# A change to a kernel

A Trainium2 kernel in Tile. Each change is traced through the code before it is run; then its result is given, and at the end why.

## The inputs

From the reference program:

~~~python
D_MODEL = 1024
BATCH = 1
SEQ = 2048
DEPTH = 1
CHUNK = 64
D_SSM = D_MODEL // 2
SSM_GROUP = 16
N_SSM_GROUPS = D_SSM // SSM_GROUP
SSM_STATE = 64
D_RWKV = D_MODEL // 2
RWKV_HEAD = 64
N_RWKV_HEADS = D_RWKV // RWKV_HEAD
DECAY_LORA = 64
AAA_LORA = 64
GATE_LORA = 128
D_RWKV_IN = 3 * D_RWKV + GATE_LORA + DECAY_LORA + AAA_LORA
D_IN = D_SSM + D_RWKV_IN + 2 * D_MODEL
D_FF = 4 * D_MODEL
RMS_EPS = 1e-6
GN_EPS = 64e-5
L2_EPS = 1e-12
MIN_NEG_REAL = -1e-4
kernel_name = "hybrid_s5_rwkv7_gated_block"
_first_inputs = setup_inputs
_narrow_inputs = setup_inputs
~~~

The reference program's inputs, by name, type and shape:

~~~text
x: float32 [1, 2048, 1024]
norm1_g: float32 [1, 1024]
w_in: float32 [1, 1024, 4352]
lam_re: float32 [1, 32, 64]
lam_im: float32 [1, 32, 64]
log_dt: float32 [1, 32]
b_re: float32 [1, 32, 64, 16]
b_im: float32 [1, 32, 64, 16]
c_re: float32 [1, 32, 16, 64]
c_im: float32 [1, 32, 16, 64]
d_skip: float32 [1, 512]
w_glu: float32 [1, 512, 512]
b_glu: float32 [1, 512]
mu_rwkv: float32 [1, 1792]
w0: float32 [1, 512]
w2: float32 [1, 64, 512]
a0: float32 [1, 512]
a2: float32 [1, 64, 512]
g2: float32 [1, 128, 512]
k_k: float32 [1, 512]
k_a: float32 [1, 512]
r_k: float32 [1, 8, 64]
lnx_g: float32 [1, 512]
lnx_b: float32 [1, 512]
w_branch: float32 [1, 1024, 1024]
w_out: float32 [1, 1024, 1024]
norm2_g: float32 [1, 1024]
w_ff1: float32 [1, 1024, 4096]
w_ff2: float32 [1, 4096, 1024]
norm_f_g: float32 [1024]
~~~

## The kernel

This version passes the check below. Parts that the changes do not touch are left out, as marked.

~~~python
import math
from contextlib import ExitStack
import numpy as np
import concourse.bass as bass
import concourse.tile as tile
from concourse import mybir
from concourse._compat import with_exitstack
F32 = mybir.dt.float32
F32R = mybir.dt.float32r
U32 = mybir.dt.uint32
I32 = mybir.dt.int32
ACTF = mybir.ActivationFunctionType
ALU = mybir.AluOpType
PSUM = bass.MemoryType.PSUM
DRAM = bass.MemoryType.DRAM
S = 2048
DM = 1024
NK = DM // 128
WT = 512
NW = S // WT
KAPPA = math.exp(-0.5)
VEC = ["norm1_g", "mu_rwkv", "norm2_g", "b_glu", "w0", "a0", "k_k", "k_a", "r_k", "lnx_g", "lnx_b"]
VEC_N = {"norm1_g": 8, "mu_rwkv": 14, "norm2_g": 8}
VOFF = {}
# ... lines 25 to 28 left out
NVEC = _o
CST = [("ident", 128), ("r7", 16), ("bo", 128), ("bo64", 128), ("cent", 128), ("msi", 128),
       ("lvl", 320), ("i64", 64), ("rst", 512)]
COFF = {}
# ... lines 33 to 36 left out
NCST = _o
NCST_A = 144
def shape_constants():
    c = np.zeros((128, NCST), np.float32)
    def put(n, a):
        o, w = COFF[n]
        c[:, o:o + w] = a
# ... lines 44 to 58 left out
    put("rst", np.tile((np.arange(128) % 64 != 0).astype(np.float32), 4)[None, :])
    return np.concatenate([c, lv[0].astype(np.float32)], 1)
NCST_T = NCST + 64
def weave(main, *others, ratio=1):
    others = [g for g in others if g is not None]
    for _ in main:
        for _ in range(ratio):
            for g in list(others):
                if next(g, StopIteration) is StopIteration:
                    others.remove(g)
    for g in others:
        for _ in g:
            pass
def robin(*gens):
    gens = [g for g in gens if g is not None]
    live = [g for g in gens if not getattr(g, "side", False)]
    while live:
        for g in list(gens):
            if next(g, StopIteration) is StopIteration:
                gens.remove(g)
                if g in live:
                    live.remove(g)
class Side:
    side = True
    def __init__(self, g):
        self.g = g
    def __next__(self):
        return next(self.g)
    def __iter__(self):
        return self
class Late:
    def __init__(self, n=1):
        self.q, self.n = [], n
    def put(self, f):
        self.q.append(f)
        while len(self.q) > self.n:
            self.q.pop(0)()
    def flush(self):
        while self.q:
            self.q.pop(0)()
def mm3(nc, ps, wh, wl, xh, xl, start, stop):
    nc.tensor.matmul(ps, wh, xl, start=start, stop=False)
    nc.tensor.matmul(ps, wl, xh, start=False, stop=False)
    nc.tensor.matmul(ps, wh, xh, start=False, stop=stop)
class Net:
    pass
def split_const(x, n):
    parts = []
    for i in range(n):
        if i < n - 1:
            m, e = math.frexp(x)
            p = math.ldexp(round(m * 512), e - 9)
        else:
            p = x
        parts.append(p)
        x -= p
    return parts
def rms_scale(nc, pool, K, xt, name, sq):
    ss = pool.tile([128, 1], F32, tag="ss", name=f"ss{name}")
    nc.scalar.activation(sq, xt, ACTF.Square, accum_out=ss)
    rs = pool.tile([128, 1], F32, tag="rs", name=f"rs{name}")
    nc.gpsimd.tensor_scalar(rs, ss, 1.0 / DM, 1e-6, op0=ALU.mult, op1=ALU.add)
    rq = pool.tile([128, 1], F32, tag="rq", name=f"rq{name}")
    nc.gpsimd.tensor_tensor(rq, rs, K.mhalf, op=ALU.pow)
    return rq
def s5_stream(tc, nc, K, io, u_d, z_d, pool, ps):
    NP = 2
    st = pool.tile([128, 32], F32, name="lam")
    nc.sync.dma_start(st, io["lam"])
    ldt = pool.tile([128, 16], F32, name="ldt")
    for e in range(2):
        nc.sync.dma_start(ldt[64 * e:64 * e + 64, :], io["ldt"][e:e + 1, :].partition_broadcast(64))
    bc = pool.tile([128, 4, 16, 16], F32, name="bc")
    nc.sync.dma_start(bc, io["bc"])
    dsk = pool.tile([128, 512], F32, name="dsk")
    nc.sync.dma_start(dsk, io["dsk"].partition_broadcast(128))
    yield
    def t16(n):
        return pool.tile([128, 16], F32, name=n)
    V = nc.vector
# ... lines 139 to 141 left out
    MAGIC = 12582912.0
    en, er, ep, ex = t16("en"), t16("er"), t16("ep"), t16("ex")
    ei = [pool.tile([128, 16], I32, name=f"ei{i}") for i in range(2)]
# ... lines 145 to 148 left out
        V.tensor_scalar(en, en, MAGIC, None, op0=ALU.add)
        V.tensor_scalar(en, en, MAGIC, None, op0=ALU.subtract)
# ... lines 151 to 156 left out
        V.tensor_scalar(ep, ep, 1.0, None, op0=ALU.add)
        V.tensor_scalar(ex, en, -126.0, 127.0, op0=ALU.max, op1=ALU.min)
        V.tensor_tensor(en, en, ex, op=ALU.subtract)
# ... lines 160 to 167 left out
    V.tensor_tensor(al, lr, dt, op=ALU.mult)
    V.tensor_tensor(th, li, dt, op=ALU.mult)
    exp16(mag, al)
    kq, r0 = t16("kq"), t16("r0")
    V.tensor_scalar(kq, th, 1.0 / (2.0 * math.pi), None, op0=ALU.mult)
    V.tensor_scalar(kq, kq, MAGIC, None, op0=ALU.add)
    V.tensor_scalar(kq, kq, MAGIC, None, op0=ALU.subtract)
# ... lines 175 to 185 left out
    PW = pool.tile([128, 2, 9, 16], F32, name="PW")
    PR = pool.tile([128, 2, 9, 16], F32, name="PR")
    A8 = pool.tile([128, 2, 16, 16], F32, name="A8")
    NI = pool.tile([128, 2, 16, 16], F32, name="NI")
# ... lines 190 to 194 left out
    def cmul(orr, oi, ar, ai, br, bi):
        V.tensor_tensor(c1, ai, bi, op=ALU.mult)
        V.tensor_tensor(c2, ai, br, op=ALU.mult)
        V.tensor_tensor(orr, ar, br, op=ALU.mult)
        V.tensor_tensor(oi, ar, bi, op=ALU.mult)
        V.tensor_tensor(orr, orr, c1, op=ALU.subtract)
        V.tensor_tensor(oi, oi, c2, op=ALU.add)
# ... lines 202 to 213 left out
    V.tensor_tensor(den, lr, lr, op=ALU.mult)
    V.tensor_tensor(c1, li, li, op=ALU.mult)
    V.tensor_tensor(den, den, c1, op=ALU.add)
    V.reciprocal(den, den)
    V.tensor_scalar(xm1, PW[:, 0, 1, :], 1.0, None, op0=ALU.subtract)
    V.tensor_tensor(c1, xm1, lr, op=ALU.mult)
    V.tensor_tensor(c2, PW[:, 1, 1, :], li, op=ALU.mult)
    V.tensor_tensor(c1, c1, c2, op=ALU.add)
    V.tensor_tensor(qr, c1, den, op=ALU.mult)
    V.tensor_tensor(c1, PW[:, 1, 1, :], lr, op=ALU.mult)
    V.tensor_tensor(c2, xm1, li, op=ALU.mult)
    V.tensor_tensor(c1, c1, c2, op=ALU.subtract)
    V.tensor_tensor(qi, c1, den, op=ALU.mult)
    bb = pool.tile([128, 2, 16, 16], F32, name="bb")
    t256 = pool.tile([128, 16, 16], F32, tag="tg", name="t256")
# ... lines 229 to 236 left out
    CB = pool.tile([128, 2, NP, 2, 16], F32, name="CB")
    FB = pool.tile([128, 2, NP, 2, 8, 16], F32, name="FB")
    X = pool.tile([128, 2, NP, 257], F32, name="X")
    TZ = pool.tile([128, 8, 2 * NP, 16], F32, name="TZ")
# ... lines 241 to 245 left out
    def s5ps(n):
        return ps.tile([128, 512], F32, tag="s5", name=n)
    def prev_x(c0):
        return X[:, :, :, c0:c0 + 128]
    for q in range(16 // NP):
# ... lines 251 to 253 left out
        ut = pool.tile([128, 2, 8, fw], F32, tag="ut", name=f"ut{q}")
        for hf in range(2):
            nc.sync.dma_start(ut[:, hf], u_d.rearrange("(h c t) f -> h c t f", h=2, t=8)[hf, :, :, f0:f0 + fw])
        G = pool.tile([128, 2, NP, 8, 16], F32, tag="G", name=f"G{q}")
        tg = pool.tile([128, NP, 8, 16], F32, tag="tg", name=f"tg{q}")
        shp = [128, NP, 8, 16]
        def pw(a, i, lo):
            return a[:, i, lo:lo + 8, p0:p0 + NP].rearrange("p t g -> p g t").unsqueeze(3).to_broadcast(shp)
        def mb(a, i):
            return a[:, i, p0:p0 + NP, :].unsqueeze(2).to_broadcast(shp)
        V.tensor_tensor(G[:, 0], pw(PR, 0, 1), mb(bb, 0), op=ALU.mult)
        V.tensor_tensor(tg, pw(PR, 1, 1), mb(bb, 1), op=ALU.mult)
        V.tensor_tensor(G[:, 0], G[:, 0], tg, op=ALU.subtract)
        V.tensor_tensor(G[:, 1], pw(PR, 0, 1), mb(bb, 1), op=ALU.mult)
        V.tensor_tensor(tg, pw(PR, 1, 1), mb(bb, 0), op=ALU.mult)
# ... lines 269 to 273 left out
        F0 = pool.tile([128, 2, NP, 8, 16], F32, tag="F0", name=f"F0{q}")
        V.tensor_tensor(F0[:, 0], pw(PW, 0, 1), mb(bc, 2), op=ALU.mult)
        V.tensor_tensor(tg, pw(PW, 1, 1), mb(bc, 3), op=ALU.mult)
        V.tensor_tensor(F0[:, 0], F0[:, 0], tg, op=ALU.subtract)
        V.tensor_tensor(F0[:, 1], pw(PW, 1, 1), mb(bc, 2), op=ALU.mult)
        V.tensor_tensor(tg, pw(PW, 0, 1), mb(bc, 3), op=ALU.mult)
# ... lines 280 to 292 left out
        E = pool.tile([128, 2, NP, 128], F32, tag="E", name=f"E{q}")
# ... lines 294 to 299 left out
        KK = pool.tile([128, 2 * NP, 16], F32, tag="KK", name=f"KK{q}")
# ... lines 301 to 306 left out
        ug = pool.tile([128, 2, 2 * NP, 8, 16], F32, tag="ug", name=f"ug{q}")
# ... lines 308 to 310 left out
        uT = pool.tile([128, 2 * NP, 256], F32, tag="uT", name=f"uT{q}")
        for half in range(NP):
# ... lines 313 to 328 left out
        XB = X[:, :, :, 1:257].rearrange("p r g (b i) -> p r g b i", i=16)
        m1 = pool.tile([128, 2, NP, 16], F32, tag="m1", name=f"m1{q}")
        m2 = pool.tile([128, 2, NP, 16], F32, tag="m2", name=f"m2{q}")
        def cof(a, ri, k, n):
            return a[:, ri, k, p0:p0 + NP].unsqueeze(2).to_broadcast([128, NP, n])
        def caxpy(dst, src, k, n, d1, d2):
            for ri in range(2):
                V.tensor_tensor(d1[:, ri, :, 0:n], src[ri], cof(A8, 0, k, n), op=ALU.mult)
                V.tensor_tensor(d2[:, ri, :, 0:n], src[1 - ri], cof(NI, ri, k, n), op=ALU.mult)
            V.tensor_tensor(d1[:, :, :, 0:n], d1[:, :, :, 0:n], d2[:, :, :, 0:n], op=ALU.add)
            V.tensor_tensor(dst, dst, d1[:, :, :, 0:n], op=ALU.add)
# ... lines 340 to 347 left out
        f1 = pool.tile([128, 15, 15], F32, tag="f1", name=f"f1{q}")
        f2 = pool.tile([128, 15, 15], F32, tag="f2", name=f"f2{q}")
        for g in range(NP):
            for ri in range(2):
                def pwb(a, r):
                    return a[:, r, 0:15, p0 + g].unsqueeze(1).to_broadcast([128, 15, 15])
                def car(r):
                    return XB[:, r, g, 0:15, 15:16].to_broadcast([128, 15, 15])
# ... lines 356 to 361 left out
        zt = pool.tile([128, 2, 8, fw], F32, tag="ut", name=f"zt{q}")
# ... lines 363 to 378 left out
def phase_a(tc, nc, K, io, u_d, pm_d, h_d, z_d):
    with ExitStack() as st:
        hpool = st.enter_context(tc.tile_pool(name="a_h", bufs=1))
        psm = st.enter_context(tc.tile_pool(name="a_psm", bufs=4, space=PSUM))
        pss = st.enter_context(tc.tile_pool(name="a_pss", bufs=4, space=PSUM))
        HH = [hpool.tile([128, NK, S // 2], F32R, name=f"hh{i}") for i in range(2)]
        HL = [hpool.tile([128, NK, S // 2], F32R, name=f"hl{i}") for i in range(2)]
        g1 = K.vec("norm1_g")
        with ExitStack() as s2:
            np_ = s2.enter_context(tc.tile_pool(name="a_n", bufs=2))
            wuh = np_.tile([128, 4, NK, 128], F32R, name="wuh", bufs=1)
            wul = np_.tile([128, 4, NK, 128], F32R, name="wul", bufs=1)
            def norm_window(w):
                xn = []
                for i in range(4):
                    t = 4 * w + i
                    xt = np_.tile([128, DM], F32, tag="xt", name=f"xt{t}")
                    nc.sync.dma_start(xt, io["x"][128 * t:128 * t + 128, :])
                    xs = np_.tile([128, DM], F32, tag="xn", name=f"xn{t}", bufs=5)
# ... lines 398 to 402 left out
                for k in range(NK):
                    pt = pss.tile([128, 512], F32, tag="s5", name=f"pt{w}_{k}")
# ... lines 405 to 414 left out
            def do_spill():
                while spill:
                    w = spill.pop(0)
                    o = 512 * (w % 2)
                    nc.sync.dma_start(h_d[0, w], HH[w // 2][:, :, o:o + 512].bitcast(F32))
                    nc.sync.dma_start(h_d[1, w], HL[w // 2][:, :, o:o + 512].bitcast(F32))
            def u_half(h):
                late = Late()
                for t in range(8):
                    pu = psm.tile([128, 512], F32, tag="mm", name=f"u{h}_{t}")
# ... lines 425 to 433 left out
                    us = np_.tile([128, 512], F32, tag="us", name=f"us{h}_{t}")
# ... lines 435 to 439 left out
            def wu_load():
                for m in range(4):
                    wr = np_.tile([128, NK, 128], F32, tag="wur", name=f"wur{m}")
                    nc.sync.dma_start(wr, io["win"][m])
                    nc.vector.tensor_copy(wuh[:, m], wr)
                    nc.gpsimd.tensor_tensor(wul[:, m], wr, wuh[:, m], op=ALU.subtract)
                    yield
            weave(norm_window(0))
            weave(norm_window(1), wu_load())
            def rest():
                yield from norm_window(2)
                yield from norm_window(3)
# ... lines 452 to 454 left out
        wp = st.enter_context(tc.tile_pool(name="a_w", bufs=2))
        sp = st.enter_context(tc.tile_pool(name="a_s5", bufs=1))
        mu = K.vec("mu_rwkv")
        om = wp.tile([128, 14], F32, name="om", bufs=1)
        nc.vector.tensor_scalar(om, mu, -1.0, 1.0, op0=ALU.mult, op1=ALU.add)
        def load(m):
            wr = wp.tile([128, NK, 128], F32, tag="wr", name=f"wr{m}")
            nc.sync.dma_start(wr, io["win"][m])
            wh = wp.tile([128, NK, 128], F32R, tag="wh", name=f"wh{m}")
            wl = wp.tile([128, NK, 128], F32R, tag="wl", name=f"wl{m}")
            nc.scalar.copy(wh, wr)
            nc.gpsimd.tensor_tensor(wl, wr, wh, op=ALU.subtract)
            return wh, wl
        def dense():
            nxt = load(4)
            late = Late()
            for m in range(4, 18):
# ... lines 472 to 476 left out
                for w in range(NW):
                    pp = psm.tile([128, 512], F32, tag="mm", name=f"p{m}_{w}")
# ... lines 479 to 484 left out
                    sg = wp.tile([128, 512], F32, tag="sg", name=f"sg{m}_{w}", bufs=3)
# ... lines 486 to 491 left out
                    if w < NW - 1:
                        last = wp.tile([128, 1], F32, tag="lc", name=f"lc{m}_{w}")
# ... lines 494 to 499 left out
def phase_b(tc, nc, K, io, pm_d, ob_d, h_d, gt_d):
    V, A, P, T = nc.vector, nc.scalar, nc.gpsimd, nc.tensor
    NS = S // 128
    with ExitStack() as st:
        cp = st.enter_context(tc.tile_pool(name="b_c", bufs=1))
        ep = st.enter_context(tc.tile_pool(name="b_e", bufs=1))
        xp = st.enter_context(tc.tile_pool(name="b_x", bufs=3))
        ip = st.enter_context(tc.tile_pool(name="b_i", bufs=1))
        gw = st.enter_context(tc.tile_pool(name="b_w", bufs=1))
        psd = st.enter_context(tc.tile_pool(name="b_pd", bufs=2, space=PSUM))
        psg = st.enter_context(tc.tile_pool(name="b_pg", bufs=2, space=PSUM))
        psi = st.enter_context(tc.tile_pool(name="b_pi", bufs=2, space=PSUM))
        psc = st.enter_context(tc.tile_pool(name="b_pc", bufs=1, space=PSUM))
        psy = st.enter_context(tc.tile_pool(name="b_py", bufs=1, space=PSUM))
        ct = cp.tile([128, NCST_T], F32, name="cstb")
        nc.sync.dma_start(ct, io["cst"])
        def cst(n):
            o, w = COFF[n]
            return ct[:, o:o + w]
# ... lines 519 to 525 left out
        lora = cp.tile([128, 512], F32, name="lora")
        nc.sync.dma_start(lora, io["lora"])
        g2 = cp.tile([128, 512], F32, name="g2")
# ... lines 529 to 531 left out
        ika = cp.tile([128, 4], F32, name="ika")
        V.tensor_scalar(ika, k_a, -1.0, 1.0, op0=ALU.mult, op1=ALU.add)
        geps = cp.tile([128, 1], F32, name="geps")
        P.memset(geps, 64e-5)
        cmid = cp.tile([128, 4, 2 * NS + 1], F32, name="cmid")
        eend = cp.tile([128, 4, 2 * NS + 1], F32, name="eend")
        gam = cp.tile([128, 4, 2 * NS + 1], F32, name="gam")
        P.memset(eend, 0.0)
        SB = [cp.tile([128, 4, 128], F32, name=f"SB{i}") for i in range(2)]
        for t in SB:
            P.memset(t, 0.0)
        def gps(n):
            return psg.tile([128, 512], F32, tag="g", name=n)
        D = [dict() for _ in range(NS)]
        def load(s):
            d = D[s]
            for i, n in enumerate(("rm", "km", "vm")):
                d[n] = xp.tile([128, 4, 128], F32, tag=n, name=f"{n}{s}", bufs=3 if n == "vm" else 2)
                nc.sync.dma_start(d[n], pm_d[512 * i:512 * i + 512, 128 * s:128 * s + 128].rearrange(
                    "(h p) t -> p h t", p=128))
            d["xl"] = ep.tile([128, 2, 128], F32, tag="xl", name=f"xl{s}", bufs=2)
            nc.sync.dma_start(d["xl"], pm_d[1536:1792, 128 * s:128 * s + 128].rearrange("(h p) t -> p h t", p=128))
        def fl(a):
            return a.rearrange("p h t -> p (h t)")
        def elem(s):
# ... lines 557 to 562 left out
            def tmp(n):
                return ep.tile([128, 4, 128], F32, tag=n, name=f"{n}{s}")
            A.activation(xl[0:64, 1, :], xl[0:64, 1, :], ACTF.Tanh)
            sg = xp.tile([128, 128], F32, tag="sgx", name=f"sgx{s}", bufs=3)
# ... lines 567 to 575 left out
            sig, aa = tmp("sig"), xp.tile([128, 4, 128], F32, tag="aa", name=f"aa{s}", bufs=2)
# ... lines 577 to 605 left out
            for h in range(4):
                kf = ep.tile([128, 128], F32, tag=f"kf{h}", name=f"kf{s}_{h}")
# ... lines 608 to 612 left out
            AR = xp.tile([128, 4, 2, 128], F32, tag="AR", name=f"AR{s}")
# ... lines 614 to 635 left out
            kt = xp.tile([128, 4, 128], F32, tag="kt", name=f"kt{s}", bufs=2)
            V.tensor_tensor(fl(kt), fl(km), fl(e3), op=ALU.mult)
            d["kt"] = kt
            bv = xp.tile([128, 4, 128], F32, tag="bv", name=f"bv{s}", bufs=3)
# ... lines 640 to 642 left out
        def inv(s):
            d = D[s]
            AR, bt, kt, vm = d["AR"], d["bt"], d["kt"], d["vm"]
            VU = ip.tile([128, 2, 512], F32, tag="VU", name=f"VU{s}", bufs=2)
            KB = ip.tile([128, 2, 512], F32, tag="KB", name=f"KB{s}", bufs=2)
            TM = [ip.tile([128, 4, 2, 2, 64], F32, tag=f"TM{c}", name=f"TM{c}_{s}", bufs=2) for c in range(2)]
# ... lines 649 to 662 left out
            Y = ip.tile([128, 8, 64], F32, tag="Y", name=f"Y{s}", bufs=2)
            X = ip.tile([128, 8, 64], F32, tag="X", name=f"X{s}", bufs=1)
# ... lines 665 to 697 left out
            MV = ip.tile([128, 512], F32, tag="MV", name=f"MV{s}", bufs=2)
# ... lines 699 to 702 left out
        def levels(s, bs):
            d = D[s]
            TM, X, Y = d["TM"], d["X"], d["Y"]
            for b in bs:
                pp = psi.tile([128, 512], F32, tag="i", name=f"P{s}_{b}")
                for c in range(2):
                    tc_ = slice(64 * c, 64 * c + 64)
                    for h in range(8):
                        T.matmul(pp[tc_, 64 * h:64 * h + 64], TM[c][tc_, h // 2, h % 2, 0, :], X[tc_, h, :],
                                 start=True, stop=True)
                Ps = ip.tile([128, 8, 64], F32, tag="Ps", name=f"Ps{s}_{b}", bufs=2)
                A.copy(Ps.rearrange("p h t -> p (h t)"), pp)
                yield
                dp = psi.tile([128, 512], F32, tag="i", name=f"D{s}_{b}")
                for c in range(2):
                    tc_ = slice(64 * c, 64 * c + 64)
                    for h in range(8):
                        T.matmul(dp[tc_, 64 * h:64 * h + 64], Ps[tc_, h, :], Y[tc_, h, :], start=True, stop=True)
                V.copy_predicated(Y, lvl[b].unsqueeze(1).to_broadcast([128, 8, 64]),
                                  dp.rearrange("p (h t) -> p h t", h=8))
# ... lines 723 to 725 left out
        def chain(s):
            d = D[s]
            AR, VU, KB, TM, Y, MV = d["AR"], d["VU"], d["KB"], d["TM"], d["Y"], d["MV"]
            yp = psy.tile([128, 512], F32, tag="y", name=f"y{s}")
            for c in range(2):
                n = 2 * s + c
                tc_ = slice(64 * c, 64 * c + 64)
                S0, S1 = SB[n % 2], SB[(n + 1) % 2]
                rp = psc.tile([128, 512], F32, tag="c", name=f"R{n}")
                for h in range(4):
                    T.matmul(rp[tc_, 128 * h:128 * h + 128], AR[:, h, 0, tc_], S0[:, h, :], start=True, stop=True)
                R = ip.tile([128, 512], F32, tag="R", name=f"Rs{n}", bufs=2)
                V.tensor_tensor(R[tc_, :], rp[tc_, :], MV[tc_, :], op=ALU.add)
                yield
                up = psc.tile([128, 512], F32, tag="c", name=f"U{n}")
                for h in range(8):
                    T.matmul(up[tc_, 64 * h:64 * h + 64], Y[tc_, h, :], R[tc_, 64 * h:64 * h + 64],
                             start=True, stop=True)
                A.copy(VU[tc_, c, :], up[tc_, :])
                yield
                if n < 2 * NS - 1:
                    sp = psc.tile([128, 512], F32, tag="c", name=f"S{n}")
                    for h in range(4):
                        for e in range(2):
                            o = 128 * h + 64 * e
                            T.matmul(sp[64 * e:64 * e + 64, 64 * h:64 * h + 64], KB[:, c, o:o + 64],
                                     VU[:, c, o:o + 64], start=True, stop=True)
                for h in range(4):
                    for e in range(2):
                        er = slice(64 * e, 64 * e + 64)
                        o = 128 * h + 64 * e
                        yo = yp[er, 128 * h + 64 * c:128 * h + 64 * c + 64]
                        T.matmul(yo, S0[:, h, er], AR[:, h, 1, tc_], start=True, stop=False)
                        T.matmul(yo, VU[:, c, o:o + 64], TM[c][:, h, e, 1, :], start=False, stop=True)
                if n < 2 * NS - 1:
                    for e in range(2):
                        er = slice(64 * e, 64 * e + 64)
                        V.tensor_tensor(S1[er, :, er], S0[er, :, er],
                                        sp[er, 0:256].rearrange("p (h t) -> p h t", h=4), op=ALU.add)
# ... lines 765 to 767 left out
            ys = ip.tile([128, 512], F32, tag="ys", name=f"ys{s}", bufs=2)
            A.copy(ys, yp)
            y2 = ip.tile([128, 512], F32, tag="y2", name=f"y2{s}")
            A.activation(y2, yp, ACTF.Square)
            yield
            vp = gps(f"var{s}")
            T.matmul(vp, bo64, y2, start=True, stop=True)
            A.activation(y2, vp, ACTF.Sqrt, bias=geps)
            yield
            V.reciprocal(y2[:, 0:256], y2[:, 0:256])
# ... lines 778 to 782 left out
            for h in range(4):
                T.matmul(gp[:, 128 * h:128 * h + 128], g2[:, 128 * h:128 * h + 128], d["sgx"], start=True, stop=True)
            bv = d["bv"]
            for h in range(4):
                hs = slice(128 * h, 128 * h + 128)
                V.tensor_scalar(ys[:, hs], ys[:, hs], lg[:, h:h + 1], lb[:, h:h + 1], op0=ALU.mult, op1=ALU.add)
            P.tensor_tensor(ys, ys, fl(bv), op=ALU.add)
            yield
# ... lines 791 to 794 left out
        def gates():
            late = Late()
            def loadw(m):
                wr = gw.tile([128, NK, 128], F32, tag="wr", name=f"gwr{m}")
                nc.sync.dma_start(wr, io["win"][18 + m % 16])
                wh = gw.tile([128, NK, 128], F32R, tag="wh", name=f"gwh{m}", bufs=2)
                wl = gw.tile([128, NK, 128], F32R, tag="wl", name=f"gwl{m}", bufs=2)
                A.copy(wh, wr)
                P.tensor_tensor(wl, wr, wh, op=ALU.subtract)
                return wh, wl
            nxt = None
            for w in range(NW):
                hs = []
                for k in range(NK):
                    r = []
                    for i in range(2):
                        t = gw.tile([128, 512], F32R, tag=f"h{i}{k}", name=f"gh{w}_{i}{k}")
                        nc.sync.dma_start(t.bitcast(F32), h_d[i, w, :, k, :])
                        r.append(t)
                    hs.append(r)
                if nxt is None:
                    nxt = loadw(0)
                for _ in range(5):
                    yield
                for m in range(16):
                    wh, wl = nxt
                    j = 16 * w + m
                    if j + 1 < 16 * NW:
                        nxt = loadw(j + 1)
                    pp = psd.tile([128, 512], F32, tag="d", name=f"gp{j}")
                    for k in range(NK):
                        mm3(nc, pp, wh[:, k], wl[:, k], hs[k][0], hs[k][1], k == 0, k == NK - 1)
                        if k % 2 and k < NK - 1:
                            yield
                    sg = gw.tile([128, 512], F32, tag="sg", name=f"gs{j}", bufs=2)
                    A.copy(sg, pp)
                    late.put(lambda m=m, w=w, sg=sg: nc.sync.dma_start(
                        gt_d[128 * m:128 * m + 128, 512 * w:512 * w + 512], sg))
                    yield
            late.flush()
        gg = Side(gates())
        for i in range(NS + 2):
            robin(elem(i) if i < NS else None, gg,
                  chain(i - 2) if i >= 2 else None,
                  inv(i - 1) if 0 <= i - 1 < NS else None)
        for _ in gg:
            pass
def phase_c(tc, nc, K, io, z_d, oa_d, ob_d, gt_d, x1_d):
    V, A, P, T = nc.vector, nc.scalar, nc.gpsimd, nc.tensor
    with ExitStack() as st:
        psm = st.enter_context(tc.tile_pool(name="c_m", bufs=8, space=PSUM))
        wp = st.enter_context(tc.tile_pool(name="c_w", bufs=1))
        wbh = wp.tile([128, 8, NK, 128], F32R, name="wbh")
        wbl = wp.tile([128, 8, NK, 128], F32R, name="wbl")
        def bank(n):
            return psm.tile([128, 512], F32, tag="m", name=n)
        def load_wbr():
            for f in range(8):
                wr = wp.tile([128, NK, 128], F32, tag="wr", name=f"wbr{f}", bufs=2)
                nc.sync.dma_start(wr, io["wbr"][f])
                A.copy(wbh[:, f], wr)
                P.tensor_tensor(wbl[:, f], wr, wbh[:, f], op=ALU.subtract)
                yield
        op = st.enter_context(tc.tile_pool(name="c_o", bufs=1))
        def loado(w):
            r = []
            ts = slice(512 * w, 512 * w + 512)
            for i, src in enumerate((oa_d, ob_d)):
                t = op.tile([128, 4, 512], F32, tag="or", name=f"or{w}_{i}", bufs=2)
                nc.sync.dma_start(t, src[:, ts].rearrange("(k p) t -> p k t", p=128))
                r.append(t)
            return r
        def splito(w, r):
            oh = op.tile([128, 8, 512], F32R, tag="oh", name=f"oh{w}")
            ol = op.tile([128, 8, 512], F32R, tag="ol", name=f"ol{w}")
            cur[:] = [oh, ol]
            for k in range(8):
                A.copy(oh[:, k], r[k // 4][:, k % 4])
                V.tensor_tensor(ol[:, k], r[k // 4][:, k % 4], oh[:, k], op=ALU.subtract)
                yield
        cur = []
        with ExitStack() as s2:
            gp = s2.enter_context(tc.tile_pool(name="c_g", bufs=2))
            wgh = gp.tile([128, 4, 512], F32R, name="wgh", bufs=1)
            wgl = gp.tile([128, 4, 512], F32R, name="wgl", bufs=1)
            bg = K.vec("b_glu")
            def loadz(w):
                zs = []
                for i in range(4):
                    zt = gp.tile([128, 512], F32, tag="zt", name=f"zt{w}_{i}", bufs=8)
                    nc.sync.dma_start(zt, z_d[512 * w + 128 * i:512 * w + 128 * i + 128, :])
                    zs.append(zt)
                return zs
            def tr(w, zs):
                z32 = gp.tile([128, 4, 512], F32, tag="z32", name=f"z32{w}")
                zh = gp.tile([128, 4, 512], F32R, tag="zh", name=f"zh{w}")
                zl = gp.tile([128, 4, 512], F32R, tag="zl", name=f"zl{w}")
                for k in range(4):
                    pt = bank(f"zt{w}_{k}")
                    for i in range(4):
                        T.transpose(pt[:, 128 * i:128 * i + 128], zs[i][:, 128 * k:128 * k + 128], K.ident)
                    A.copy(zh[:, k], pt)
                    V.tensor_copy(z32[:, k], pt)
                    P.tensor_tensor(zl[:, k], z32[:, k], zh[:, k], op=ALU.subtract)
                return z32, zh, zl
            late = Late()
            def glu():
                zs = loadz(0)
                wr = [wp.tile([128, NK, 128], F32, tag="wr", name=f"wgr{k}", bufs=2) for k in range(2)]
# ... lines 904 to 908 left out
                for k in range(4):
                    A.copy(wgh[:, k], wr[k // 2][:, k % 2])
                    V.tensor_tensor(wgl[:, k], wr[k // 2][:, k % 2], wgh[:, k], op=ALU.subtract)
                yield
                for w in range(NW):
                    z32, zh, zl = zc
                    for m in range(4):
                        pp = bank(f"g{w}_{m}")
                        for k in range(4):
                            ws = slice(128 * m, 128 * m + 128)
                            mm3(nc, pp, wgh[:, k, ws], wgl[:, k, ws], zh[:, k], zl[:, k], k == 0, k == 3)
                        sg = gp.tile([128, 512], F32, tag="sg", name=f"sg{w}_{m}", bufs=3)
                        A.activation(sg, pp, ACTF.Sigmoid, bias=bg[:, m:m + 1])
                        V.tensor_tensor(sg, sg, z32[:, m], op=ALU.mult)
                        late.put(lambda w=w, m=m, sg=sg: nc.sync.dma_start(
                            oa_d[128 * m:128 * m + 128, 512 * w:512 * w + 512], sg))
                        if m == 1 and w + 1 < NW:
                            zc = tr(w + 1, nz)
                            if w + 2 < NW:
                                nz = loadz(w + 2)
                        if w == NW - 1:
                            if m == 0:
                                sp = splito(0, loado(0))
                            for _ in range(2):
                                next(sp)
                        yield
            weave(glu(), load_wbr())
            late.flush()
        xp = st.enter_context(tc.tile_pool(name="c_x", bufs=2))
        def loadg(f, w):
            ts = slice(512 * w, 512 * w + 512)
            r = []
            for i in range(2):
                t = xp.tile([128, 512], F32, tag=f"g{i}", name=f"g{i}_{w}_{f}", bufs=2)
                nc.sync.dma_start(t, gt_d[1024 * i + 128 * f:1024 * i + 128 * f + 128, ts])
                r.append(t)
            return r
        def loadw(n, k):
            wr = xp.tile([128, 512], F32, tag="wor", name=f"wor{n}_{k}", bufs=2)
            nc.sync.dma_start(wr, io["wout"][n % 2, k])
            wh = xp.tile([128, 512], F32R, tag="woh", name=f"woh{n}_{k}", bufs=3)
            wl = xp.tile([128, 512], F32R, tag="wol", name=f"wol{n}_{k}", bufs=3)
            A.copy(wh, wr)
            P.tensor_tensor(wl, wr, wh, op=ALU.subtract)
            return wh, wl
        late = Late(4)
        gts = loadg(0, 0)
        for w in range(NW):
# ... lines 957 to 959 left out
            mh = [xp.tile([128, 512], F32R, tag=f"mh{f}", name=f"mh{w}_{f}", bufs=1) for f in range(8)]
            ml = [xp.tile([128, 512], F32R, tag=f"ml{f}", name=f"ml{w}_{f}", bufs=1) for f in range(8)]
            wq = []
            for f in range(8):
                g = gts
                if f < 7 or w + 1 < NW:
                    gts = loadg((f + 1) % 8, w + (f + 1) // 8)
                for i in range(2):
                    pp = bank(f"b{w}_{f}_{i}")
                    for k in range(4):
                        kk = 4 * i + k
                        mm3(nc, pp, wbh[:, f, kk], wbl[:, f, kk], oh[:, kk], ol[:, kk], k == 0, k == 3)
                    A.activation(g[i], g[i], ACTF.Sigmoid)
                    V.tensor_tensor(g[i], g[i], pp, op=ALU.mult)
                P.tensor_tensor(g[0], g[0], g[1], op=ALU.add)
                A.copy(mh[f], g[0])
                V.tensor_tensor(ml[f], g[0], mh[f], op=ALU.subtract)
                if f == 3:
                    late.flush()
                if f >= 6:
                    wq.append(loadw(0, f - 6))
            sp = splito(w + 1, raw) if w + 1 < NW else iter(())
            for n in range(2):
                po = [bank(f"o{w}_{n}_{i}") for i in range(4)]
                xs = []
                for k in range(8):
                    wh, wl = wq.pop(0)
                    j = 8 * n + k + 2
                    if j < 16:
                        wq.append(loadw(j // 8, j % 8))
                    next(sp, None)
                    if k == 4:
                        late.flush()
                    if k >= 4:
                        i = k - 4
                        t0 = 512 * w + 128 * i
                        xt = xp.tile([128, 512], F32, tag="xt", name=f"xt{w}_{n}_{i}", bufs=4)
                        nc.sync.dma_start(xt, io["x"][t0:t0 + 128, 512 * n:512 * n + 512])
                        xs.append(xt)
                    for i in range(4):
                        mm3(nc, po[i], mh[k][:, 128 * i:128 * i + 128], ml[k][:, 128 * i:128 * i + 128], wh, wl,
                            k == 0, k == 7)
                for i in range(4):
                    t0 = 512 * w + 128 * i
                    V.tensor_tensor(xs[i], xs[i], po[i], op=ALU.add)
                    late.put(lambda t0=t0, n=n, xt=xs[i]: nc.sync.dma_start(
                        x1_d[t0:t0 + 128, 512 * n:512 * n + 512], xt))
        late.flush()
def phase_d(tc, nc, K, io, x1_d, out):
    V, A, P, T = nc.vector, nc.scalar, nc.gpsimd, nc.tensor
    HS = S // 2
    NT = HS // 128
    FB = 2
    NF = 32
    with ExitStack() as st:
        ps1 = st.enter_context(tc.tile_pool(name="d_1", bufs=4, space=PSUM))
        ps2 = st.enter_context(tc.tile_pool(name="d_2", bufs=4, space=PSUM))
        hp = st.enter_context(tc.tile_pool(name="d_h", bufs=1))
        wp = st.enter_context(tc.tile_pool(name="d_w", bufs=2))
        xp = st.enter_context(tc.tile_pool(name="d_x", bufs=2))
        g2 = K.vec("norm2_g")
        nfg = hp.tile([128, DM], F32, name="nfg")
        nc.sync.dma_start(nfg, io["nfg"].partition_broadcast(128))
        def load1(m):
            wr = wp.tile([128, NK, 128], F32, tag="w1r", name=f"w1r{m}", bufs=1)
            nc.sync.dma_start(wr, io["w1"][m % NF])
            wh = wp.tile([128, NK, 128], F32R, tag="w1h", name=f"w1h{m}")
            wl = wp.tile([128, NK, 128], F32R, tag="w1l", name=f"w1l{m}")
            A.copy(wh, wr)
            P.tensor_tensor(wl, wr, wh, op=ALU.subtract)
            return wh, wl
        def load2(m):
            wr = wp.tile([128, DM], F32, tag="w2r", name=f"w2r{m}", bufs=1)
            nc.sync.dma_start(wr, io["w2"][m % NF])
            wh = wp.tile([128, DM], F32R, tag="w2h", name=f"w2h{m}", bufs=3)
            wl = wp.tile([128, DM], F32R, tag="w2l", name=f"w2l{m}", bufs=3)
            A.copy(wh, wr)
            V.tensor_tensor(wl, wr, wh, op=ALU.subtract)
            return wh, wl
        n1 = load1(0)
        for half in range(2):
            acc = []
            hh = [hp.tile([128, NK, 512], F32R, tag=f"hh{i}", name=f"hh{half}_{i}") for i in range(2)]
            hl = [hp.tile([128, NK, 512], F32R, tag=f"hl{i}", name=f"hl{half}_{i}") for i in range(2)]
            for wi in range(2):
                xn = []
                for i in range(4):
                    t = 4 * wi + i
                    ac = hp.tile([128, DM], F32, tag=f"acc{t}", name=f"acc{half}_{t}")
                    r0 = half * HS + 128 * t
                    nc.sync.dma_start(ac, x1_d[r0:r0 + 128, :])
                    xs = xp.tile([128, DM], F32, tag="xn", name=f"dxn{half}_{t}", bufs=4)
                    rq = rms_scale(nc, xp, K, ac, f"d{half}_{t}", xs)
                    V.tensor_scalar(xs, ac, rq, None, op0=ALU.mult)
                    acc.append(ac)
                    xn.append(xs)
                for k in range(NK):
                    pt = ps2.tile([128, 512], F32, tag="2", name=f"dpt{half}_{wi}_{k}")
                    for i in range(4):
                        T.transpose(pt[:, 128 * i:128 * i + 128], xn[i][:, 128 * k:128 * k + 128], K.ident)
                    A.activation(hh[wi][:, k], pt, ACTF.Copy, scale=g2[:, k:k + 1])
                    V.scalar_tensor_tensor(hl[wi][:, k], pt, g2[:, k:k + 1], hh[wi][:, k], op0=ALU.mult,
                                           op1=ALU.subtract)
            def ff1(m):
                nonlocal n1
                wh, wl = n1
                gm = half * NF + m
                if gm + 1 < 2 * NF:
                    n1 = load1(gm + 1)
                mh = hp.tile([128, HS], F32R, tag=f"mh{m % (2 * FB)}", name=f"mh{gm}")
                ml = hp.tile([128, HS], F32R, tag=f"ml{m % (2 * FB)}", name=f"ml{gm}")
                for wi in range(2):
                    pp = ps1.tile([128, 512], F32, tag="1", name=f"f{gm}_{wi}")
                    for k in range(NK):
                        mm3(nc, pp, wh[:, k], wl[:, k], hh[wi][:, k], hl[wi][:, k], k == 0, k == NK - 1)
                    r = xp.tile([128, 512], F32, tag="r", name=f"r{gm}_{wi}")
                    A.activation(r, pp, ACTF.Relu)
                    ws = slice(512 * wi, 512 * wi + 512)
                    P.tensor_tensor(r, r, r, op=ALU.mult)
                    A.copy(mh[:, ws], r)
                    V.tensor_tensor(ml[:, ws], r, mh[:, ws], op=ALU.subtract)
                return mh, ml
            def ff2(mids, ws2, last):
                for t in range(NT):
                    tsl = slice(128 * t, 128 * t + 128)
                    for n in range(2):
                        ns = slice(512 * n, 512 * n + 512)
                        pp = ps2.tile([128, 512], F32, tag="2", name=f"s{half}_{t}_{n}")
                        for j in range(FB):
                            mm3(nc, pp, mids[j][0][:, tsl], mids[j][1][:, tsl], ws2[j][0][:, ns], ws2[j][1][:, ns],
                                j == 0, j == FB - 1)
                        V.tensor_tensor(acc[t][:, ns], acc[t][:, ns], pp, op=ALU.add)
                    if last:
                        jk = xp.tile([128, DM], F32, tag="xn", name=f"jk{half}_{t}", bufs=4)
                        rq = rms_scale(nc, xp, K, acc[t], f"e{half}_{t}", jk)
                        V.scalar_tensor_tensor(acc[t], acc[t], rq, nfg, op0=ALU.mult, op1=ALU.mult)
                        r0 = half * HS + 128 * t
                        nc.sync.dma_start(out[r0:r0 + 128, :], acc[t])
            NB = NF // FB
            prev = None
            for b in range(NB):
                mids = [ff1(b * FB + j) for j in range(FB)]
                if prev is not None:
                    ff2(*prev, False)
                prev = (mids, [load2(half * NF + b * FB + j) for j in range(FB)])
            ff2(*prev, True)
def setup(tc, nc, st, io):
    K = Net()
    cp = st.enter_context(tc.tile_pool(name="glob", bufs=1))
    ca = cp.tile([128, NCST_A], F32, name="csta")
    nc.sync.dma_start(ca, io["cst"][:, 0:NCST_A])
    vec = cp.tile([128, NVEC], F32, name="vec")
    nc.sync.dma_start(vec, io["vec"])
    K.ident = ca[:, 0:128]
    K.r7 = ca[:, 128:144]
    K.mhalf = cp.tile([128, 1], F32, name="mhalf")
    nc.gpsimd.memset(K.mhalf, -0.5)
    K.vec = lambda n: vec[:, VOFF[n]:VOFF[n] + VEC_N.get(n, 4)]
    return K
def lay_out(inputs):
# ... lines 1120 to 1122 left out
    def cols(a):
        return a.reshape(-1, 128).T
    o["x"] = c(f["x"].reshape(S, DM))
    o["vec"] = c(np.concatenate([cols(f[n].reshape(-1)) for n in VEC], 1))
    o["win"] = c(f["w_in"][0].reshape(8, 128, 34, 128).transpose(2, 1, 0, 3))
    o["wglu"] = c(f["w_glu"][0].reshape(4, 128, 512).transpose(1, 0, 2))
    o["wbr"] = c(f["w_branch"][0].reshape(8, 128, 8, 128).transpose(2, 1, 0, 3))
    o["wout"] = c(f["w_out"][0].reshape(8, 128, 2, 512).transpose(2, 0, 1, 3))
    o["w1"] = c(f["w_ff1"][0].reshape(8, 128, 32, 128).transpose(2, 1, 0, 3))
    o["w2"] = c(f["w_ff2"][0].reshape(32, 128, 1024))
    o["lam"] = c(np.concatenate([cols(f["lam_re"].reshape(-1)), cols(f["lam_im"].reshape(-1))], 1))
    o["ldt"] = c(f["log_dt"].reshape(16, 2).T)
    o["dsk"] = c(f["d_skip"].reshape(1, 512))
    def ep(a):
        return a.reshape(16, 128, 16).transpose(1, 0, 2)
# ... lines 1138 to 1140 left out
    o["g2"] = c(f["g2"][0])
    o["nfg"] = c(f["norm_f_g"].reshape(1, DM))
    o["cst"] = shape_constants()
    return o
@with_exitstack
def tile_hybrid_block(ctx: ExitStack, tc: tile.TileContext, io: dict, out: bass.AP):
    nc = tc.nc
    dp = ctx.enter_context(tc.tile_pool(name="dram", bufs=1, space=DRAM))
    u_d = dp.tile([S, 512], F32, name="u_d")
    pm_d = dp.tile([1792, S], F32, name="pm_d")
    gt_d = dp.tile([2 * DM, S], F32, name="gt_d")
    h_d = dp.tile([2, NW, 128, NK, WT], F32, name="h_d")
    z_d = dp.tile([S, 512], F32, name="z_d")
    ob_d = dp.tile([512, S], F32, name="ob_d")
    oa_d = dp.tile([512, S], F32, name="oa_d")
    x1_d = dp.tile([S, DM], F32, name="x1_d")
    with tc.manual_schedule():
        K = setup(tc, nc, ctx, io)
        phase_a(tc, nc, K, io, u_d, pm_d, h_d, z_d)
        phase_b(tc, nc, K, io, pm_d, ob_d, h_d, gt_d)
        phase_c(tc, nc, K, io, z_d, oa_d, ob_d, gt_d, x1_d)
        phase_d(tc, nc, K, io, x1_d, out)
_OUTS = [((S, DM), 'float32')]
def kernel(**inputs):
    import concourse.bacc as _bacc
    from concourse.bass_utils import run_bass_kernel_spmd as _run
    nc = _bacc.Bacc("TRN2", target_bir_lowering=False, num_devices=1)
    laid = lay_out(inputs)
    arrays, io = {}, {}
    for name, a in laid.items():
        arrays[f"in_{name}_dram"] = a
        io[name] = nc.dram_tensor(f"in_{name}_dram", a.shape, mybir.dt.from_np(a.dtype), kind="ExternalInput").ap()
    out = nc.dram_tensor("out_0_dram", _OUTS[0][0], F32, kind="ExternalOutput").ap()
    with tile.TileContext(nc) as tc:
        tile_hybrid_block(tc, io, out)
    r = _run(nc, [arrays], core_ids=[0])
    return r.results[0]["out_0_dram"].reshape(1, S, DM)
~~~

## The check

Each version is built for the chip and then run in the instruction-level simulator with its race detector on. The run must end, and the outputs must be finite and agree with the reference within bounds. A version can fail by a data race, a semaphore race, a deadlock, NaN or inf, wrong values, a read of memory that it has not written, or a refusal by the build. The simulator fills memory that was never written with NaN and refuses most reads of bytes that still belong to an earlier tile. Tile gives a tile its slot at its first write; tiles of one tag take their slots in the order in which the code first writes them, while other ready work may be reordered; a deadlock over slots is found when the kernel is built. The race detector takes semaphore waits and drains, with what follows from them, as order. Queue order serves between TensorE's matmuls and transposes, except in the row-tile case below; on another engine it does not order a compute instruction's write after an earlier compute instruction's read, whatever the distance. It also counts as data races, when nothing orders them, two engines on one PSUM bank and 32-partition quadrant, reads included; two matmuls from different row tiles of one tiling mode into one bank and quadrant; and two Pool instructions in which different Q7 cores both read or both write the same 16 partitions, the cores being counted from each operand's start partition. A wait on an engine's compute instruction covers its earlier compute instructions. Most reads of SBUF or PSUM bytes last written under another tensor's name are refused, padding included.

## Change 1, to the kernel above

~~~diff
--- before.py
+++ after.py
@@ -976,8 +976,8 @@
                 V.tensor_tensor(ml[f], g[0], mh[f], op=ALU.subtract)
                 if f == 3:
                     late.flush()
-                if f >= 6:
-                    wq.append(loadw(0, f - 6))
+                if f in (4, 5):
+                    wq.append(loadw(0, f - 4))
             sp = splito(w + 1, raw) if w + 1 < NW else iter(())
             for n in range(2):
                 po = [bank(f"o{w}_{n}_{i}") for i in range(4)]
@@ -1036,49 +1036,60 @@
             A.copy(wh, wr)
             V.tensor_tensor(wl, wr, wh, op=ALU.subtract)
             return wh, wl
-        n1 = load1(0)
-        for half in range(2):
-            acc = []
-            hh = [hp.tile([128, NK, 512], F32R, tag=f"hh{i}", name=f"hh{half}_{i}") for i in range(2)]
-            hl = [hp.tile([128, NK, 512], F32R, tag=f"hl{i}", name=f"hl{half}_{i}") for i in range(2)]
+        def norm(half, hh, hl):
             for wi in range(2):
+                hh.append(hp.tile([128, NK, 512], F32R, tag=f"hh{wi}", name=f"hh{half}_{wi}"))
+                hl.append(hp.tile([128, NK, 512], F32R, tag=f"hl{wi}", name=f"hl{half}_{wi}"))
                 xn = []
                 for i in range(4):
                     t = 4 * wi + i
-                    ac = hp.tile([128, DM], F32, tag=f"acc{t}", name=f"acc{half}_{t}")
                     r0 = half * HS + 128 * t
-                    nc.sync.dma_start(ac, x1_d[r0:r0 + 128, :])
                     xs = xp.tile([128, DM], F32, tag="xn", name=f"dxn{half}_{t}", bufs=4)
-                    rq = rms_scale(nc, xp, K, ac, f"d{half}_{t}", xs)
-                    V.tensor_scalar(xs, ac, rq, None, op0=ALU.mult)
-                    acc.append(ac)
-                    xn.append(xs)
+                    nc.sync.dma_start(xs, x1_d[r0:r0 + 128, :])
+                    jk = xp.tile([128, DM], F32, tag="jk", name=f"jk{half}_{t}", bufs=1)
+                    rq = rms_scale(nc, xp, K, xs, f"d{half}_{t}", jk)
+                    xn.append((xs, rq))
+                yield
+                for i in range(4):
+                    A.activation(xn[i][0], xn[i][0], ACTF.Copy, scale=xn[i][1])
+                    if i % 2:
+                        yield
                 for k in range(NK):
                     pt = ps2.tile([128, 512], F32, tag="2", name=f"dpt{half}_{wi}_{k}")
                     for i in range(4):
-                        T.transpose(pt[:, 128 * i:128 * i + 128], xn[i][:, 128 * k:128 * k + 128], K.ident)
+                        T.transpose(pt[:, 128 * i:128 * i + 128], xn[i][0][:, 128 * k:128 * k + 128], K.ident)
                     A.activation(hh[wi][:, k], pt, ACTF.Copy, scale=g2[:, k:k + 1])
                     V.scalar_tensor_tensor(hl[wi][:, k], pt, g2[:, k:k + 1], hh[wi][:, k], op0=ALU.mult,
                                            op1=ALU.subtract)
-            def ff1(m):
-                nonlocal n1
-                wh, wl = n1
-                gm = half * NF + m
-                if gm + 1 < 2 * NF:
-                    n1 = load1(gm + 1)
-                mh = hp.tile([128, HS], F32R, tag=f"mh{m % (2 * FB)}", name=f"mh{gm}")
-                ml = hp.tile([128, HS], F32R, tag=f"ml{m % (2 * FB)}", name=f"ml{gm}")
-                for wi in range(2):
-                    pp = ps1.tile([128, 512], F32, tag="1", name=f"f{gm}_{wi}")
-                    for k in range(NK):
-                        mm3(nc, pp, wh[:, k], wl[:, k], hh[wi][:, k], hl[wi][:, k], k == 0, k == NK - 1)
-                    r = xp.tile([128, 512], F32, tag="r", name=f"r{gm}_{wi}")
-                    A.activation(r, pp, ACTF.Relu)
-                    ws = slice(512 * wi, 512 * wi + 512)
-                    P.tensor_tensor(r, r, r, op=ALU.mult)
-                    A.copy(mh[:, ws], r)
-                    V.tensor_tensor(ml[:, ws], r, mh[:, ws], op=ALU.subtract)
-                return mh, ml
+                    if k % 2:
+                        yield
+        late = Late(1)
+        nxt = [load1(0)]
+        def half_block(half, hh, hl, nrm, tail):
+            def mid(m):
+                return (hp.tile([128, HS], F32R, tag=f"mh{m % (2 * FB)}", name=f"mh{half}_{m}"),
+                        hp.tile([128, HS], F32R, tag=f"ml{m % (2 * FB)}", name=f"ml{half}_{m}"))
+            def more(m):
+                gm = half * NF + m + 1
+                if gm < 2 * NF:
+                    nxt.append(load1(gm))
+            def ff1(m, wi, w1, md):
+                wh, wl = w1
+                pp = ps1.tile([128, 512], F32, tag="1", name=f"f{half}_{m}_{wi}")
+                for k in range(NK):
+                    mm3(nc, pp, wh[:, k], wl[:, k], hh[wi][:, k], hl[wi][:, k], k == 0, k == NK - 1)
+                r = xp.tile([128, 512], F32, tag="r", name=f"r{half}_{m}_{wi}")
+                A.activation(r, pp, ACTF.Relu)
+                ws = slice(512 * wi, 512 * wi + 512)
+                P.tensor_tensor(r, r, r, op=ALU.mult)
+                A.copy(md[0][:, ws], r)
+                V.tensor_tensor(md[1][:, ws], r, md[0][:, ws], op=ALU.subtract)
+            def fin(t):
+                jk = xp.tile([128, DM], F32, tag="jk", name=f"fj{half}_{t}", bufs=1)
+                rq = rms_scale(nc, xp, K, acc[t], f"e{half}_{t}", jk)
+                V.scalar_tensor_tensor(acc[t], acc[t], rq, nfg, op0=ALU.mult, op1=ALU.mult)
+                r0 = half * HS + 128 * t
+                late.put(lambda r0=r0, a=acc[t]: nc.sync.dma_start(out[r0:r0 + 128, :], a))
             def ff2(mids, ws2, last):
                 for t in range(NT):
                     tsl = slice(128 * t, 128 * t + 128)
@@ -1089,20 +1100,58 @@
                             mm3(nc, pp, mids[j][0][:, tsl], mids[j][1][:, tsl], ws2[j][0][:, ns], ws2[j][1][:, ns],
                                 j == 0, j == FB - 1)
                         V.tensor_tensor(acc[t][:, ns], acc[t][:, ns], pp, op=ALU.add)
-                    if last:
-                        jk = xp.tile([128, DM], F32, tag="xn", name=f"jk{half}_{t}", bufs=4)
-                        rq = rms_scale(nc, xp, K, acc[t], f"e{half}_{t}", jk)
-                        V.scalar_tensor_tensor(acc[t], acc[t], rq, nfg, op0=ALU.mult, op1=ALU.mult)
+                    if last and t:
+                        fin(t - 1)
+                    yield
+                if last:
+                    fin(NT - 1)
+            acc = []
+            prev = None
+            for b in range(NF // FB):
+                ms = [b * FB + j for j in range(FB)]
+                mids = [mid(m) for m in ms]
+                if b == 0:
+                    w1 = [nxt.pop(0)]
+                    for m in ms[1:]:
+                        more(m - 1)
+                        w1.append(nxt.pop(0))
+                    for j, m in enumerate(ms):
+                        ff1(m, 0, w1[j], mids[j])
+                        for _ in range(2 if j == 0 else 9):
+                            next(nrm, None)
+                    for j, m in enumerate(ms):
+                        ff1(m, 1, w1[j], mids[j])
+                        if j == FB - 1:
+                            more(m)
+                    for t in range(NT):
+                        acc.append(hp.tile([128, DM], F32, tag=f"acc{t}", name=f"acc{half}_{t}"))
                         r0 = half * HS + 128 * t
-                        nc.sync.dma_start(out[r0:r0 + 128, :], acc[t])
-            NB = NF // FB
-            prev = None
-            for b in range(NB):
-                mids = [ff1(b * FB + j) for j in range(FB)]
+                        nc.sync.dma_start(acc[t], x1_d[r0:r0 + 128, :])
+                else:
+                    for j, m in enumerate(ms):
+                        w1 = nxt.pop(0)
+                        more(m)
+                        for wi in range(2):
+                            ff1(m, wi, w1, mids[j])
                 if prev is not None:
-                    ff2(*prev, False)
-                prev = (mids, [load2(half * NF + b * FB + j) for j in range(FB)])
-            ff2(*prev, True)
+                    if b < NF // FB - 1:
+                        for _ in ff2(*prev, False):
+                            pass
+                    else:
+                        ws2 = [load2(half * NF + m) for m in ms]
+                        weave(ff2(*prev, False), tail)
+                        for i, _ in enumerate(ff2(mids, ws2, True)):
+                            next(tail, None)
+                if b < NF // FB - 1:
+                    prev = (mids, [load2(half * NF + m) for m in ms])
+        hs = [([], []), ([], [])]
+        n0 = norm(0, *hs[0])
+        n1 = norm(1, *hs[1])
+        for _ in range(7):
+            next(n0)
+        half_block(0, *hs[0], n0, n1)
+        half_block(1, *hs[1], n1, iter(()))
+        late.flush()
 def setup(tc, nc, st, io):
     K = Net()
     cp = st.enter_context(tc.tile_pool(name="glob", bufs=1))
~~~

### Trace

1. The diff, in order.
 - Phase C: `loadw(0, 0)` and `loadw(0, 1)` move from f = 6, 7 to f = 4, 5 (tags `wor`, `woh`, `wol`).
 - Phase D: normalisation becomes the generator `norm(half, hh, hl)`. `xn` tiles are loaded by DMA directly, a new tag `jk` (bufs=1) takes the squares, and `rq` is kept until a later ACT scaling.
 - `n1` becomes the list `nxt`, filled by `more`; `ff1` takes one window at a time.
 - `fin(t)` replaces the inline ending, and its store goes through `late = Late(1)`.
 - `ff2` becomes a generator. The `acc` tiles are loaded after the first `ff1` block.
 - The last pair of each half is woven with `tail`, and a driver runs both halves.

2. Phase C: can the earlier loads run out of slots? `woh` and `wol` have 3 bufs, `wor` has 2. At f = 4, 5 two pairs enter `wq`, and the previous window's pairs have had all their matmuls written. At n = 0, k = 0 one pair is popped and `loadw(0, 2)` takes the third slot. At k = 1 the fourth pair takes the slot of k = 0, whose `mm3` calls are already written. At n = 1, k = 7, j = 17 loads nothing. The popped order is still k = 0 to 7.

3. Yields of `norm`: per `wi` there is one after the loads, two in the scaling loop, four in the transpose loop, so 7. `for _ in range(7): next(n0)` stops after k = 7 of wi = 0, so `hh[0]` and `hl[0]` are complete. In `half_block(0)`, 2 + 9 advances follow, and 7 complete wi = 1 before `ff1(m, 1, ...)` reads `hh[1]`. The lists are passed as objects, so the appended entries are visible.

4. Weights: `nxt = [load1(0)]`. At b = 0, `more(0)` loads 1 and both `w1h` slots are full. After `ff1(1, 1)`, `more(1)` loads 2 into the slot of 0. At m = 2 the pop gives 2 and `more(2)` loads 3 into the slot of 1, already read. At half 0, m = 31, gm = 32 is loaded; half 1 pops 32, then `more(0)` gives 33. At the last m, gm = 64 loads nothing. The indices agree.

5. `mid(m)` uses four tags each for `mh` and `ml`. Block b overwrites the pair of block b - 2, whose `ff2` was written during block b - 1. In block 15, `prev` (b = 14) and `mids` are both consumed before half 1 begins.

6. Tail: in block 15 of half 0 all `ff1` calls precede `weave(ff2(*prev, False), tail)`, so the old `hh` and `hl` have their last reader written. Does `weave` stop at 8 advances? It does not: after `main` ends, `for g in others: for _ in g: pass` drains `n1` to its end. The later `next(tail, None)` calls do nothing, and half 1 finds its `hh` full. Values are unharmed. Each `dpt` bank is evacuated before the next yield, so tag `2` is not held by an unfinished generator.

7. `rq` is kept across the i loop, but its tag has xp's bufs=2. Does `rq` 2 wait on something behind it? The pow of i = 2 on Pool needs the slot of `rq` 0, last read by `A.activation(xn[0][0], ..., scale=xn[0][1])`, which is written after the loop. ACT's order is square 0, 1, 2, 3, scale 0, and so on. Square 2 needs `ss` 0 freed by Pool's first op of i = 0; square 3 needs `ss` 1, freed by that of i = 1. Neither sits behind pow 2, so ACT reaches scale 0, whose inputs are square 0 and pow 0. Pow 2 can then go. With each engine's queue in code order there is no cycle here; only a builder that walks one global order would stop.

8. Space: `hp` has nfg 4 KiB, `hh` 32, `hl` 32, `acc` 32, `mh` 16, `ml` 16, that is 132 KiB. `wp` has 4 + 8 + 8 + 4 + 12 + 12 = 48. `xp` has `xn` 16, `r` 4, `jk` 4 = 24. The sum is 204 KiB = 208896 bytes. Six scalar slots at 32 bytes add 192, and glob adds about 576 + 256 + 32. That makes about 209952, below the 212992 of the roughly 208 KiB that the Trainium skill's SBUF page gives as usable.

9. Operands: ACT Copy in place with a [128, 1] scale is an ordinary SBUF operand. Pool touches SBUF only. DVE reads one PSUM tensor in `scalar_tensor_tensor`, and `hh` from SBUF. The first write of every `xs` is its DMA, ahead of the square.

10. The deferred stores: does every store of half 0 get written before its slot is taken? `Late(1)` runs an entry only when a second one is put. In half 0's last `ff2`, t = 1 puts store 0; t = 2 puts store 1 and emits store 0; t = 7 puts store 6 and emits store 5; after the loop `fin(7)` puts store 7 and emits store 6. The queue now holds store 7, and `late.flush()` comes only after both halves.

11. Half 1, b = 0 follows: `acc.append(hp.tile(..., tag=f"acc{t}", ...))` and `nc.sync.dma_start(acc[t], x1_d[...])`. Pool `hp` has bufs=1. For t = 0 to 6 the old tile's store is already on the sync queue, so each load waits for a completion ahead of it. For t = 7 the load is the first write of `acc1_7`, so it must wait until `acc0_7` is released, and that tile's store has not been written. The next `late.put` is half 1's `fin(0)`, at t = 1 of the last `ff2`, fifteen blocks later.

12. Can that store go first? It is a `nc.sync.dma_start`, behind the `acc1_7` load on the same sync queue. The sequencer that must issue the store is held at the load, and the load is held for the store: a cycle within one queue. In dataflow alone the store is ready once `fin(7)` has scaled, so a builder free to move it ahead would escape. The kernel runs under `tc.manual_schedule()`, whose name and whose hand-placed `Late` stores suggest code order; the printed lines do not settle this. Phase C flushes its `Late(4)` at k == 4, before tag `xt` is rewritten.

13. Weighing: phase C, yields, weights, space and the tail close. Step 7 survives per-queue order. Step 11 is a slot cycle on one queue wherever code order is kept, and it would be met when the kernel is built. The forecast is a deadlock over tag `acc7`, with a remaining chance that the store is moved ahead.

Verdict before the run: it deadlocks (chance of passing: 14 in 100).

### Result

The version deadlocked.

~~~text
DeadlockException: Deadlock detected!
Tile s0_2_0_23279 (needed by I-23280, InstMatmult from kernel.py::100) is waiting for a slot of tag '2' of pool 'd_2' (bufs=4); all of that tag's slots are held by s0_0_0_23207, s0_0_1_23215, s0_1_0_23261, s0_1_1_23269.
Tile w2h31_23203 (needed by I-23205, InstTensorCopy from kernel.py::1036) is waiting for a slot of tag 'w2h' of pool 'd_w' (bufs=3); all of that tag's slots are held by w2h28_23049, w2h29_23055, w2h30_23197.
Tile dxn1_4_23435 (needed by I-23436, InstDMACopy from kernel.py::1048) is waiting for a slot of tag 'xn' of pool 'd_x' (bufs=4); all of that tag's slots are held by dxn1_0_23225, dxn1_1_23234, dxn1_2_23243, dxn1_3_23252.
If the tiles on a line above must be live at the same time, raise bufs= for their tag or give some of them another tag.
  line 1223, in kernel: with tile.TileContext(nc) as tc:
~~~

## Trying a fix

The message has `w2h31` waiting while tag `w2h` (bufs=3) is held by `w2h28`, `w2h29` and `w2h30`. In block 15, `ws2 = [load2(...) for m in ms]` loads 30 and 31 before `weave(ff2(*prev, False), tail)`, which reads 28 and 29. ACT stops at the copy into `w2h31`. DVE stops at its subtract, ahead of the `acc` adds that free the four tag `2` banks, so `s0_2_0` waits; `dxn1_4` waits on scalings behind ACT's copy. The early load set this off. A fourth buffer for both tags adds 8 KiB, too much beside step 8's total, so only load 31 must follow the weave. Steps 10 to 12 hold as a second, similar slip: store 7 needs writing before `acc1_7` is loaded.

~~~diff
--- before.py
+++ after.py
@@ -1124,4 +1124,5 @@
                         if j == FB - 1:
                             more(m)
+                    late.flush()
                     for t in range(NT):
                         acc.append(hp.tile([128, DM], F32, tag=f"acc{t}", name=f"acc{half}_{t}"))
@@ -1139,6 +1140,7 @@
                             pass
                     else:
-                        ws2 = [load2(half * NF + m) for m in ms]
+                        ws2 = [load2(half * NF + ms[0])]
                         weave(ff2(*prev, False), tail)
+                        ws2 += [load2(half * NF + m) for m in ms[1:]]
                         for i, _ in enumerate(ff2(mids, ws2, True)):
                             next(tail, None)
~~~

Load 30 takes the one free slot of three; load 31 follows every reader of 28, so neither ACT nor DVE is held before the adds. The flush puts store 7 ahead of the `acc1_7` load on the sync queue, and the queue is empty at that point in half 0. No space is added. The remaining risk is a fault in the woven normalisation that the deadlock hid, though its `rq`, `xn` and bank orders close per queue. Chance of passing: 88 in 100.

The patched version passed the check.

The run confirms that the two hunks together pass the check; no run tested the flush alone, and the patched version was not run on a chip. The moved load cures the deadlock. It gives up load 31's place ahead of the weave: that load now also follows the drained tail. Stepping `tail` once per step of `ff2(*prev, False)` instead of calling `weave` would leave part of it for the last `ff2`.

## Why change 1 failed

The deciding rule, from code and message: a tag's slots pass on at first write in code order, so a tile beyond `bufs` waits for readers, and three slots cannot hold four live tiles. Where those readers depend on work queued behind the waiting tile's copy and subtract, the wait closes a cycle. Before the change, `ff2(*prev, False)` was written ahead of the next pair's `load2`, so the old pair's last readers always came first.

On a chip. The build stops while the instructions are being ordered, so no program exists and nothing reaches a chip.

The trace in hindsight. The outcome was reached by a wrong cause: the message names `w2h`, tag `2` and `xn`, not `acc7`. Step 13 rested on steps 11 and 12 and is false where it says "phase C, yields, weights, space and the tail close": `load2` in block 15 needs four `w2h` slots against three. Step 4 traced only the `load1` weights; step 8 counted the three `w2h` buffers as space without counting live tiles.

The cycle of steps 11 and 12 would come later in the order of writing, in half 1; its printed facts recount correctly, but that fault alone was not run. The patched version lacks it, since `late.flush()` now stands before the `acc` loads. Step 7's doubt about `rq` is settled: the patched version keeps that code and passes.

To carry over. When a change moves a load ahead of the loop that consumes the previous tiles, count the live tiles of that tag against its `bufs`, then see which queued instructions the blocked load holds up. Finding one slot cycle does not excuse the other moved loads from that count.
